# A change to a kernel

A Trainium2 kernel in Tile. Each change is traced through the code before it is run; then its result is given, and at the end why.

## The inputs

From the reference program:

~~~python
D_MODEL = 1024
BATCH = 1
SEQ = 1024
DEPTH = 1
D_HEAD = 64
A_WIDTH = D_MODEL // 4
B_HEADS = (D_MODEL // 2) // D_HEAD
B_WIDTH = B_HEADS * D_HEAD
C_WIDTH = D_MODEL // 4
D_MIX = A_WIDTH + B_WIDTH + C_WIDTH
SPLIT_SIZES = (A_WIDTH, A_WIDTH, A_WIDTH,
               B_WIDTH, B_WIDTH, B_WIDTH,
               C_WIDTH, C_WIDTH)
IN_COLS = sum(SPLIT_SIZES)
DILATED_BRANCHES = ((128, 1), (512, 4), (2048, 16))
BLK = 128
NUM_BUCKETS = 32
MAX_DISTANCE = 2048
SHORT_CONV = 3
CONFORMER_CONV = 31
FFN_CONV = 3
D_FF = ((8 * D_MODEL // 3 + 127) // 128) * 128
EPS = 1e-6
NEG = -1e30
kernel_name = 'hybrid_shortconv_dilatedattn_conformer_trunk'
_drawn_inputs = setup_inputs
def setup_inputs(seed: int = 0) -> dict:
    key = jax.random.key(seed)
    ks = jax.random.split(key, 20)
    f32 = jnp.float32
    def nrm(k, shape, scale):
        return jax.random.normal(k, shape, f32) * scale
    return {
        'x': nrm(ks[0], (BATCH, SEQ, D_MODEL), 1.0),
        'norm_mix_g': 1.0 + nrm(ks[1], (DEPTH, D_MODEL), 0.02),
        'w_in': nrm(ks[2], (DEPTH, D_MODEL, IN_COLS), D_MODEL ** -0.5),
        'conv_a_w': nrm(ks[3], (DEPTH, SHORT_CONV, A_WIDTH), SHORT_CONV ** -0.5),
        'conv_c_w': nrm(ks[4], (DEPTH, CONFORMER_CONV, C_WIDTH), CONFORMER_CONV ** -0.5),
        'conv_c_b': nrm(ks[5], (DEPTH, C_WIDTH), 0.02),
        'ln_c_g': 1.0 + nrm(ks[6], (DEPTH, C_WIDTH), 0.02),
        'ln_c_b': nrm(ks[7], (DEPTH, C_WIDTH), 0.02),
        'out_norm_g': 1.0 + nrm(ks[8], (DEPTH, D_MIX), 0.02),
        'w_out': nrm(ks[9], (DEPTH, D_MIX, D_MODEL), D_MIX ** -0.5),
        'norm_ffn_g': 1.0 + nrm(ks[10], (DEPTH, D_MODEL), 0.02),
        'w_up': nrm(ks[11], (DEPTH, D_MODEL, 2 * D_FF), D_MODEL ** -0.5),
        'conv_f_w': nrm(ks[12], (DEPTH, FFN_CONV, 2 * D_FF), FFN_CONV ** -0.5),
        'w_down': nrm(ks[13], (DEPTH, D_FF, D_MODEL), D_FF ** -0.5),
        'rel_bias': nrm(ks[14], (NUM_BUCKETS, B_HEADS), 0.5),
        'final_g': 1.0 + nrm(ks[15], (D_MODEL,), 0.02),
    }
def setup_inputs(seed=0):
    import zlib
    import numpy as np
    out = dict(_drawn_inputs(seed))
    spreads = {}
    factors = {'conv_c_b': 3.675,
     'ln_c_g': 5.919,
     'ln_c_b': 7.292,
     'out_norm_g': 3.947,
     'norm_ffn_g': 5.157,
     'final_g': 2.867}
    for name, (base, spread) in spreads.items():
        noise = np.random.default_rng([zlib.crc32(name.encode()), seed]).standard_normal(out[name].shape)
        drawn = base * np.exp(spread * noise) if base else spread * noise
        out[name] = __import__('jax').numpy.asarray(drawn.astype(out[name].dtype))
    for name, factor in factors.items():
        out[name] = (out[name] * factor).astype(out[name].dtype)
    return out
~~~

## The kernel

This version passes the check below. Parts that the changes do not touch are left out, as marked.

~~~python
from contextlib import ExitStack
import math
import numpy as np
import concourse.bass as bass
import concourse.tile as tile
from concourse import mybir
F32 = mybir.dt.float32
F32R = mybir.dt.float32r
AF = mybir.ActivationFunctionType
ALU = mybir.AluOpType
P = 128
S = 1024
D = 1024
KT = D // P
TT = S // P
NH = 8
DFF = 2816
FT = DFF // P
EPS = 1e-6
NB = 32
MAXD = 2048
L = 1152
OFF = {}
# ... lines 24 to 28 left out
NPAR = _o
def body(tc, x_t, par, cst, rel, oneh, nlnc, wc, w_cols, wv, w_out, w_up, w_down, out):
    nc = tc.nc
    es = ExitStack()
    V, A, G, T = nc.vector, nc.scalar, nc.gpsimd, nc.tensor
    def pool(name, side=None, space=None, bufs=1):
        kw = dict(name=name, bufs=bufs)
        if space is not None:
            kw["space"] = space
        if side is not None:
            kw["side"] = side
        if space != bass.MemoryType.DRAM:
            kw["reuse_waits"] = "tile"
        cm = tc.tile_pool(**kw)
        return cm, cm.__enter__()
    def close(*cms):
        for cm in cms:
            cm.__exit__(None, None, None)
    PS = bass.MemoryType.PSUM
# ... lines 48 to 50 left out
    c_const, const = pool("const", "left")
    c_w, wp = pool("w", "right")
    def f(ap):
        return ap.bitcast(F32)
    def split(src, hi, lo, lo_eng, g=None):
        if g is None:
            A.copy(hi, src)
            lo_eng.tensor_tensor(out=lo, in0=src, in1=f(hi), op=ALU.subtract)
        else:
            A.activation(out=hi, in_=src, func=AF.Copy, scale=g)
            V.scalar_tensor_tensor(out=lo, in0=src, scalar=g, in1=f(hi),
                                        op0=ALU.mult, op1=ALU.subtract)
    def load_w(src, pl=None, lo_eng=None):
        pl = pl or wp
        raw = wp.tile([P, 1024], F32, name="w_raw", tag="w_raw", bufs=2)
        nc.sync.dma_start(out=raw, in_=src)
        nb = 2 if pl is wp else 3
        hi = pl.tile([P, 1024], F32R, name="w_hi", tag="w_hi", bufs=nb)
        lo = pl.tile([P, 1024], F32R, name="w_lo", tag="w_lo", bufs=nb)
        split(raw, hi, lo, lo_eng or G)
        return hi, lo
    def mm3(ps, whi, wlo, xhi, xlo, start, stop):
        T.matmul(ps, whi, xhi, start=start, stop=False)
        T.matmul(ps, whi, xlo, start=False, stop=False)
        T.matmul(ps, wlo, xhi, start=False, stop=stop)
    pr = const.tile([P, NPAR], F32, name="pr")
    nc.scalar.dma_start(out=pr, in_=par)
    ident = const.tile([P, P], F32, name="ident")
    nc.scalar.dma_start(out=ident, in_=cst)
    ones = const.tile([P, 1], F32, name="ones")
    V.memset(ones, 1.0)
    def col(name, i):
        return pr[:, OFF[name] + i:OFF[name] + i + 1]
    def stat_cols(psum, sq_tiles, scale, eps, nt, pl, tag="mm"):
        st = psum.tile([P, 8], F32, name="st_ps", tag=tag)
        for t in range(nt):
            for i, q in enumerate(sq_tiles):
                T.matmul(st[:, t:t + 1], q[:, t * P:(t + 1) * P], ones,
                         start=(i == 0), stop=(i == len(sq_tiles) - 1))
        c = pl.tile([P, 8], F32, name="st_c", tag="st_c", bufs=4)
        if eps is None:
            V.tensor_scalar(out=c[:, :nt], in0=st[:, :nt], scalar1=scale, scalar2=None, op0=ALU.mult)
        else:
            V.tensor_scalar(out=c[:, :nt], in0=st[:, :nt], scalar1=scale, scalar2=eps,
                            op0=ALU.mult, op1=ALU.add)
            A.activation(out=c[:, :nt], in_=c[:, :nt], func=AF.Sqrt)
            V.reciprocal(out=c[:, :nt], in_=c[:, :nt])
        return c
    n_scr = [0]
    def bcast_rows(psum, c, nrow, pl, tag="mm"):
        tp = psum.tile([P, P], F32, name="tr_ps", tag=tag)
        T.transpose(out=tp[:nrow, :], in_=c[:, :nrow], identity=ident)
        r = pl.tile([16, P], F32, name="tr_r", tag="tr_r", bufs=2)
        V.tensor_copy(r[:nrow], tp[:nrow, :])
        n_scr[0] += 1
        d = dr.tile([nrow, P], F32, name=f"scr{n_scr[0]}")
        nc.sync.dma_start(out=d, in_=r[:nrow])
        return d
    def bcast(psum, c, dst, tag="mm"):
        d = bcast_rows(psum, c, 8, const, tag)
        nc.sync.dma_start(out=dst, in_=d.rearrange("(o a) b -> o (a b)", o=1).broadcast_to([P, S]))
    c_mm, mm = pool("mm", space=PS, bufs=4)
    def mmt(name):
        return mm.tile([P, 1024], F32, name=name, tag="mm")
    c_y, yp = pool("y", "right")
    yb = [yp.tile([P, S], F32, name=f"yb{i}") for i in range(4)]
    c_x, xp = pool("xg", "right")
    xh = [xp.tile([P, S], F32R, name=f"xh{k}") for k in range(KT)]
    xl = [xp.tile([P, S], F32R, name=f"xl{k}") for k in range(KT)]
    r1b = xp.tile([P, S], F32, name="r1b")
    c_a0, a0 = pool("a0", "left")
    c_ev, ev = pool("ev", "left")
    yc = [ev.tile([P, S], F32, name=f"yc{i}") for i in range(2)]
    def evt(name):
        return ev.tile([P, 1054], F32, name=name, tag="ev", bufs=6)
    acc = evt("acc")
    grp = [mmt(f"c{i}") for i in range(3)]
    grp_mm = []
    def group(k, hi, lo):
        for i in range(3):
            b = (k % 2) * 384 + i * P
            for h in range(2):
                hs = slice(h * 512, (h + 1) * 512)
                mm3(grp[i][:, hs], hi[:, b:b + P], lo[:, b:b + P], xh[k][:, hs], xl[k][:, hs],
                    k == 0, k == KT - 1)
    for k in range(KT):
        if k % 2 == 0:
            raw = wp.tile([P, 1024], F32, name="w_raw", tag="w_raw", bufs=2)
            nc.sync.dma_start(out=raw[:, :768].rearrange("p (b c) -> p b c", b=2),
                              in_=wc[k:k + 2].rearrange("b p c -> p b c"))
            hi = wp.tile([P, 1024], F32R, name="w_hi", tag="w_hi", bufs=2)
            lo = wp.tile([P, 1024], F32R, name="w_lo", tag="w_lo", bufs=2)
            split(raw[:, :768], hi[:, :768], lo[:, :768], G)
        xr = yb[k] if k < 4 else (yc[k - 4] if k < 6 else a0.tile([P, S], F32, name="g", tag="g", bufs=2))
        nc.sync.dma_start(out=xr, in_=x_t[k * P:(k + 1) * P, :])
        split(xr, xh[k], xl[k], V, col("g1", k))
        sq = acc if k == 0 else evt("sq")
        A.activation(out=sq[:, :S], in_=xr, func=AF.Square)
# ... lines 149 to 155 left out
        if k == 7:
            r1c = stat_cols(mm, [acc], 1.0 / D, EPS, 8, const)
            r1col = const.tile([P, 8], F32, name="r1col")
            V.tensor_copy(r1col, r1c)
            bcast(mm, r1col, r1b)
            for q in grp_mm:
                group(*q)
    def proj(i, name):
        hi, lo = load_w(w_cols[i])
        ps = mmt(name)
        for k in range(KT):
            for h in range(2):
                hs = slice(h * 512, (h + 1) * 512)
                ks = slice(k * P, (k + 1) * P)
                mm3(ps[:, hs], hi[:, ks], lo[:, ks], xh[k][:, hs], xl[k][:, hs], k == 0, k == KT - 1)
        return ps
    u = [evt("u0"), None]
    PADC = 30
    def c_val(i, ps):
        G.memset(u[i][:, :PADC], 0.0)
        V.tensor_tensor(out=u[i][:, PADC:PADC + S], in0=ps, in1=r1b, op=ALU.mult)
    def c_gate(i, ps):
        t = evt("gt")
        V.tensor_tensor(out=t[:, :S], in0=ps, in1=r1b, op=ALU.mult)
        A.activation(out=t[:, :S], in_=t[:, :S], func=AF.Sigmoid)
        V.tensor_tensor(out=u[i][:, PADC:PADC + S], in0=u[i][:, PADC:PADC + S], in1=t[:, :S], op=ALU.mult)
    def c_conv(i, taps):
        for j in taps:
            if j == 30:
                A.activation(out=yc[i], in_=u[i][:, PADC:PADC + S], func=AF.Identity,
                             scale=col("cwc", 30 * 2 + i), bias=col("cbc", i))
            else:
                V.scalar_tensor_tensor(out=yc[i], in0=u[i][:, j:j + S], scalar=col("cwc", j * 2 + i), in1=yc[i],
                                       op0=ALU.mult, op1=ALU.add)
# ... lines 190 to 195 left out
    vd = dr.tile([TT, P, NH * P], F32, name="vd")
    vps = [mmt(f"v{i}") for i in range(4)]
    for k in range(KT):
        if k % 2 == 0:
            raw = wp.tile([P, 1024], F32, name="w_raw", tag="w_raw", bufs=2)
            nc.sync.dma_start(out=raw.rearrange("p (b c) -> p b c", b=2),
                              in_=wv[k:k + 2].rearrange("b p c -> p b c"))
            hi = wp.tile([P, 1024], F32R, name="w_hi", tag="w_hi", bufs=2)
            lo = wp.tile([P, 1024], F32R, name="w_lo", tag="w_lo", bufs=2)
# ... lines 205 to 211 left out
    NFREE = 30
    for i, j in conv[:NFREE]:
        c_conv(i, (j,))
    for t0 in range(0, TT, 2):
        vts = []
        for t in (t0, t0 + 1):
            pv = vps[t0 // 2][:, (t % 2) * 512:(t % 2) * 512 + 512].rearrange("p (h c) -> p h c", c=64)
            vt = ev.tile([P, 8, 2, 64], F32R, name="vt", tag="fr", bufs=6)
# ... lines 220 to 225 left out
    def conv_rest(n):
        with tc.issue_after(vlast.ins):
            for i, j in conv[cpos[0]:cpos[0] + n]:
                c_conv(i, (j,))
        cpos[0] += n
    cpos = [NFREE]
    fs = dr.tile([NH, P, L], F32, name="fs")
    rel_t = evt("rel_t")[:, :P]
    V.memset(rel_t, 0.0)
    nc.scalar.dma_start(out=rel_t[:NB, :NH], in_=rel)
    def bias_strips():
        for lo_, w in ((0, 512), (512, 512), (1024, 128)):
            fps = mmt("fps")
            oq = evt("oq")
            nc.scalar.dma_start(out=oq[:, :w], in_=oneh[:, lo_:lo_ + w])
            nc.scalar.dma_start(out=oq[:NH, 512:512 + w], in_=nlnc[:, lo_:lo_ + w])
            T.matmul(fps[:, :w], rel_t, oq[:, :w], start=True, stop=True)
            V.scalar_tensor_tensor(out=oq[:NH, 512:512 + w], in0=fps[:NH, :w], scalar=-1.0,
                                   in1=oq[:NH, 512:512 + w], op0=ALU.mult, op1=ALU.add)
            nc.scalar.dma_start(out=fs[:, :, lo_:lo_ + w],
                                in_=oq[:NH, 512:512 + w].rearrange("h (o l) -> h o l", o=1).broadcast_to([NH, P, w]))
    def sumsq(tiles, pl_tile):
        a = pl_tile("ss_a")
        for i, t in enumerate(tiles):
            if i == 0:
                A.activation(out=a[:, :S], in_=t, func=AF.Square)
            else:
                s = pl_tile("ss_s")
                A.activation(out=s[:, :S], in_=t, func=AF.Square)
                V.tensor_tensor(out=a[:, :S], in0=a[:, :S], in1=s[:, :S], op=ALU.add)
        return a
    qk = [dr.tile([2, P, S], F32, name=f"qk{i}") for i in range(8)]
    def proj_qk(i, pos, tmp=None):
        ps = proj(pos, "qk")
        t = tmp[0] if tmp else evt("qt")
        if i < 4:
            V.scalar_tensor_tensor(out=t[:, :S], in0=ps, scalar=-0.125, in1=r1b, op0=ALU.mult, op1=ALU.mult)
        else:
            V.tensor_tensor(out=t[:, :S], in0=ps, in1=r1b, op=ALU.mult)
        if tmp:
            hi, lo = tmp[1:]
        else:
            hi = ev.tile([P, S], F32R, name="q_hi", tag="fr", bufs=6)
            lo = ev.tile([P, S], F32R, name="q_lo", tag="fr", bufs=6)
        split(t[:, :S], hi, lo, V)
        nc.sync.dma_start(out=qk[i][0], in_=f(hi))
        nc.sync.dma_start(out=qk[i][1], in_=f(lo))
    yd = [dr.tile([P, S], F32, name=f"yd{i}") for i in range(4)]
    def a_gate(i):
        t = evt("ah")
        V.tensor_tensor(out=t[:, :S], in0=proj(1 + 3 * i, "ah"), in1=r1b, op=ALU.mult)
        G.tensor_tensor(out=t[:, :S], in0=t[:, :S], in1=r1b, op=ALU.mult)
        return t
    def a_conv(i, t):
        pd = evt("pd")
        G.memset(pd[:, :2], 0.0)
        V.tensor_tensor(out=pd[:, 2:2 + S], in0=proj(2 + 3 * i, "ac"), in1=t[:, :S], op=ALU.mult)
        A.activation(out=t[:, :S], in_=pd[:, 2:2 + S], func=AF.Copy, scale=col("cwa", 2 * 2 + i))
        for j in (1, 0):
            V.scalar_tensor_tensor(out=t[:, :S], in0=pd[:, j:j + S], scalar=col("cwa", j * 2 + i),
                                   in1=t[:, :S], op0=ALU.mult, op1=ALU.add)
        G.tensor_tensor(out=t[:, :S], in0=t[:, :S], in1=r1b, op=ALU.mult)
    def a_out(i, t):
        V.tensor_tensor(out=yb[i], in0=proj(3 + 3 * i, "ab"), in1=t[:, :S], op=ALU.mult)
    def group_norm(ys, ids, a):
        c = stat_cols(mm, [a], 1.0 / 256, EPS, 8, const)
        rb = evt("gn_r")
        bcast(mm, c, rb[:, :S])
        for y_, i in zip(ys, ids):
            V.scalar_tensor_tensor(out=y_, in0=y_, scalar=col("gout", i), in1=rb[:, :S],
                                   op0=ALU.mult, op1=ALU.mult)
            nc.sync.dma_start(out=yd[i % 4], in_=y_)
# ... lines 298 to 300 left out
    a_conv(0, t0)
# ... lines 302 to 304 left out
    lna = evt("ln_a")
    V.tensor_tensor(out=lna[:, :S], in0=yc[0], in1=yc[1], op=ALU.add)
    t1 = a_gate(1)
    a_conv(1, t1)
    a_out(1, t1)
    c = stat_cols(mm, [lna], 1.0 / 256, None, 8, const)
    lnm = evt("ln_m")
    bcast(mm, c, lnm[:, :S])
    aa = sumsq(yb[:2], evt)
    proj_qk(0, 7)
    group_norm(yb[:2], (0, 1), aa)
    for i in (0, 1):
        V.tensor_tensor(out=yc[i], in0=yc[i], in1=lnm[:, :S], op=ALU.subtract)
    a = sumsq(yc, evt)
    proj_qk(4, 8)
    bias_strips()
    c = stat_cols(mm, [a], 1.0 / 256, EPS, 8, const)
    lnr = evt("ln_r")
    bcast(mm, c, lnr[:, :S])
    for i in (0, 1):
        V.scalar_tensor_tensor(out=yc[i], in0=yc[i], scalar=col("lng", i), in1=lnr[:, :S],
                               op0=ALU.mult, op1=ALU.mult)
        A.activation(out=yc[i], in_=yc[i], func=AF.Silu, bias=col("lnb", i))
    ac = sumsq(yc, evt)
    proj_qk(1, 9)
    proj_qk(5, 10, (yb[2], yb[3].bitcast(F32R), yb[2].bitcast(F32R)))
    group_norm(yc, (6, 7), ac)
    close(c_ev, c_mm)
    c_a1, a1 = pool("a1", "left")
    c_ps, psS = pool("psS", space=PS, bufs=1)
    c_ps2, psL = pool("psL", space=PS, bufs=1)
    c_pt, psT = pool("psT", space=PS, bufs=2)
    c_pv, psV = pool("psV", space=PS, bufs=2)
    c_pf, psF = pool("psF", space=PS, bufs=1)
    def load_head(h):
        j, s = h // 2, (h % 2) * 64
        sa = a0.tile([P, S], F32R, name="sa", tag="sa", bufs=2)
        sb = a0.tile([P, S], F32R, name="sb", tag="sb", bufs=2)
        sm = a0.tile([P, S], F32R, name="sm", tag="sm", bufs=2)
        g = a0.tile([P, S], F32, name="g", tag="g", bufs=2)
        vv = a0.tile([P, TT, P], F32R, name="vv", tag="vv", bufs=2)
        for dst, src in ((sa, qk[j][0:1]), (sb, qk[j][1:2])):
            G.dma_start(out=dst, in_=src[:, s:s + 64, :].broadcast_to([2, 64, S]))
        G.dma_start(out=sm, in_=qk[4 + j][:, s:s + 64, :])
        fv = fs[h].rearrange("p l -> (p l)")[127:127 + P * (L - 1)].rearrange("(p l) -> p l", p=P)
        nc.sync.dma_start(out=g, in_=fv[:, :S])
        G.dma_start(out=vv, in_=vd[:, :, h * P:(h + 1) * P].rearrange("t p c -> p t c"))
        return sa, sb, sm, g, vv
    NPT = 3
    pth = [a1.tile([P, 4 * P], F32R, name=f"pth{i}") for i in range(NPT)]
    ptl = [a1.tile([P, 4 * P], F32R, name=f"ptl{i}") for i in range(NPT)]
    NPZ = 2
    pzh = [a1.tile([P, 4 * P], F32R, name=f"pzh{i}") for i in range(NPZ)]
    pzl = [a1.tile([P, 4 * P], F32R, name=f"pzl{i}") for i in range(NPZ)]
# ... lines 359 to 361 left out
    den = [a1.tile([P, 16], F32, name=f"den{j}") for j in range(4)]
    mn = a1.tile([P, 64], F32, name="mn")
    SEG = {0: [256], 1: [256], 2: [384], 3: [512], 4: [512, 256], 5: [512, 256], 6: [512, 384], 7: [512, 512]}
    heads = {0: load_head(0), 1: load_head(1)}
    def score(h, qi):
        sa, sb, sm, g, _ = heads[h]
        n = (qi + 1) * P
        if qi < 4:
            ps = psS.tile([P, 512], F32, name="s_ps", tag="s_ps")
        else:
            ps = psL.tile([P, 1024], F32, name="l_ps", tag="l_ps")
        o = 0
        for w in SEG[qi]:
            T.matmul(ps[:, o:o + w], sa[:, qi * P:(qi + 1) * P], sm[:, o:o + w], start=True, stop=False)
            T.matmul(ps[:, o:o + w], sb[:, qi * P:(qi + 1) * P], sm[:, o:o + w], start=False, stop=True)
            o += w
        p = a1.tile([P, (qi // 2 + 1) * 256], F32, name=f"p{qi // 2}", tag=f"p{qi // 2}", bufs=2)
        ix = h * 8 + qi
        m0 = 896 - P * qi
        V.tensor_tensor_reduce(out=p[:, :n], in0=ps[:, :n], in1=g[:, m0:m0 + n], op0=ALU.add, op1=ALU.min,
                               scale=1.0, scalar=3e38, accum_out=mn[:, ix:ix + 1])
        dc = (h % 2) * 8 + qi
        A.activation(out=p[:, :n], in_=p[:, :n], func=AF.Exp, scale=-1.0, bias=mn[:, ix:ix + 1],
                     accum_out=den[h // 2][:, dc:dc + 1])
        return p
    pvt = {}
    def t_chunk(h, pi, k0):
        p0, p1 = prob.get((h, 2 * pi)), prob.get((h, 2 * pi + 1))
        last = k0 == 2 * pi
        bl = [(p0, k0), (p1, k0)] + ([] if last else [(p0, k0 + 1)]) + [(p1, k0 + 1)]
        tp = psT.tile([P, 512], F32, name="t_ps", tag="t_ps")
        for i, (p, kj) in enumerate(bl):
            T.transpose(out=tp[:, i * P:(i + 1) * P], in_=p[:, kj * P:(kj + 1) * P], identity=ident)
        n = len(bl) * P
        if last:
            i = cnt["pz"] % NPZ
            cnt["pz"] += 1
            th, tl, o = pzh[i], pzl[i], P
        else:
            i = cnt["pt"] % NPT
            cnt["pt"] += 1
            th, tl, o = pth[i], ptl[i], 0
        A.copy(th[:, o:o + n], tp[:, :n])
        V.tensor_tensor(out=tl[:, o:o + n], in0=tp[:, :n], in1=f(th[:, o:o + n]), op=ALU.subtract)
        return h, pi, k0, th, tl
    def pv_chunk(h, pi, k0, th, tl):
        nk = 2 * pi + 2
        last = k0 == 2 * pi
        if pi % 2 == 0 and k0 == 0:
            pvt[h] = psV.tile([P, 512], F32, name="pv_ps", tag="pv_ps")
        ov = pvt[h][:, (pi % 2) * 256:(pi % 2) * 256 + 256]
        vv = heads[h][4]
        for kj in (k0, k0 + 1):
            w = vv[:, kj, :]
            for ii, t in enumerate((th, tl)):
                if not last:
                    r = t[:, (kj - k0) * 256:(kj - k0) * 256 + 256]
                elif kj == k0:
                    r = t[:, P:3 * P]
                else:
                    z = t[:, :P]
                    r = bass.AP(tensor=z.tensor, offset=z.offset, ap=[z.ap[0], [3 * P, 2], [1, P]])
                T.matmul(ov, w, r, start=(kj == 0 and ii == 0), stop=(kj == nk - 1 and ii == 1))
        if pi % 2 == 1 and last:
            pv = pvt[h]
            s, o = (0, 64) if h % 2 == 0 else (64, 0)
            tmp = a1.tile([P, 512], F32, name="pv_t", tag="pv_t", bufs=2)
            A.copy(tmp[s:s + 64, :], pv[o:o + 64, :])
            hs = slice((pi // 2) * 512, (pi // 2) * 512 + 512)
            V.tensor_tensor(out=yb[h // 2][s:s + 64, hs], in0=pv[s:s + 64, :], in1=tmp[s:s + 64, :], op=ALU.add)
            if pi == 3 and h % 2 == 1:
                finish_pair(h // 2)
    def pair_den(j):
        V.reciprocal(out=den[j], in_=den[j])
        d = bcast_rows(psT, den[j], 16, const, tag="t_ps")
        rb = a1.tile([P, S], F32, name="rden", tag="rden", bufs=1)
        for z in range(2):
            nc.sync.dma_start(out=rb[z * 64:(z + 1) * 64, :],
                              in_=d[z * 8:(z + 1) * 8].rearrange("(o a) b -> o (a b)", o=1).broadcast_to([64, S]))
        return rb
    def finish_pair(j):
        V.tensor_tensor(out=yb[j], in0=yb[j], in1=rden.pop(j), op=ALU.mult)
    rden = {}
    def more_qk():
        for i, pos in ((2, 11), (6, 12), (3, 13), (7, 14)):
            whi, wlo = load_w(w_cols[pos])
            for h in range(2):
                hs = slice(h * 512, (h + 1) * 512)
                ps = psF.tile([P, 512], F32, name="f_ps", tag="f_ps")
                for k in range(KT):
                    ks = slice(k * P, (k + 1) * P)
                    mm3(ps, whi[:, ks], wlo[:, ks], xh[k][:, hs], xl[k][:, hs], k == 0, k == KT - 1)
                    yield 1
                t = a1.tile([P, 512], F32, name="f_t", tag="f_t", bufs=1)
                if i < 4:
                    V.scalar_tensor_tensor(out=t, in0=ps, scalar=-0.125, in1=r1b[:, hs], op0=ALU.mult, op1=ALU.mult)
                else:
                    V.tensor_tensor(out=t, in0=ps, in1=r1b[:, hs], op=ALU.mult)
                hi = a1.tile([P, 512], F32R, name="f_hi", tag="f_hi", bufs=1)
                lo = a1.tile([P, 512], F32R, name="f_lo", tag="f_lo", bufs=1)
                split(t, hi, lo, G)
                nc.sync.dma_start(out=qk[i][0][:, hs], in_=f(hi))
                nc.sync.dma_start(out=qk[i][1][:, hs], in_=f(lo))
    fill = more_qk()
    fill_done = []
    yh, yl = [None] * 8, [None] * 8
    later = {}
    def post_a():
        later["yhl"], yp2 = pool("yhl", "right")
        for i in range(8):
            yh[i] = yp2.tile([P, S], F32R, name=f"yh{i}")
            yl[i] = yp2.tile([P, S], F32R, name=f"yl{i}")
        for i in (6, 7, 0, 1):
            t = wp.tile([P, 1024], F32, name="w_raw", tag="w_raw", bufs=2)
            nc.sync.dma_start(out=t, in_=yd[i % 4])
            yield
            split(t, yh[i], yl[i], V)
            yield
    def filler(n):
        for _ in range(n):
            if next(fill, 0) == 0:
                fill_done.append(1)
                return
    prob = {}
    chunks = [(h, pi, k0) for h in range(NH) for pi in range(4) for k0 in range(0, 2 * pi + 2, 2)]
    AHEAD, LAG = 3, 2
    due = {}
    for i, (h, pi, k0) in enumerate(chunks):
# ... lines 490 to 492 left out
    def emit_scores(i):
        for h, qi in due.get(i, ()):
            prob[h, qi] = score(h, qi)
    emit_scores(-1)
    pend = []
    post = None
    NF = 64
    done = 0
    for i, ch in enumerate(chunks):
        emit_scores(i)
        want = min(NF, (i + 1) * 3 // 2)
        filler((want - done + 1) // 2)
        pend.append(t_chunk(*ch))
        if ch[1:] == (3, 6) and ch[0] % 2 == 1:
            rden[ch[0] // 2] = pair_den(ch[0] // 2)
        filler((want - done) - (want - done + 1) // 2)
        done = want
        if i == 45:
            filler(1)
            close(c_x)
            post = post_a()
        if len(pend) > LAG:
            pv_chunk(*pend.pop(0))
        if i % 10 == 3 and 10 < i < 70:
            heads[i // 10 + 1] = load_head(i // 10 + 1)
        if post is not None and i % 2:
            next(post, None)
    for q in pend:
        pv_chunk(*q)
        next(post, None)
    for _ in post:
        pass
    close(c_pf, c_pv, c_pt, c_ps2, c_ps)
    c_mm, mm = pool("mm3", space=PS, bufs=4)
    close(c_a1, c_a0)
    c_h, hp = pool("h2", "left")
    hh_ = [hp.tile([P, S], F32R, name=f"hh{k}") for k in range(KT)]
    hl_ = [hp.tile([P, S], F32R, name=f"hl{k}") for k in range(KT)]
    r2b = hp.tile([P, S], F32, name="r2b")
    c_e3, e3 = pool("e3", "left")
    rbb = e3.tile([P, S], F32, name="rbb")
    acc2 = e3.tile([P, S], F32, name="acc2")
    def out_mm(ps, w, ks):
        for k in ks:
            for h in range(2):
                hs = slice(h * 512, (h + 1) * 512)
                kk = slice(k * P, (k + 1) * P)
                mm3(ps[:, hs], w[0][:, kk], w[1][:, kk], yh[k][:, hs], yl[k][:, hs],
                    k == ks[0], k == ks[-1])
    AC, BB = (6, 7, 0, 1), (2, 3, 4, 5)
    wo = {d: load_w(w_out[d]) for d in (0, 1)}
    pac, pbb = {}, {}
    for d in (0, 1):
        pac[d] = mmt("oac")
        out_mm(pac[d], wo[d], AC)
    for j in range(4):
        split(yb[j], yh[2 + j], yl[2 + j], V, col("gout", 2 + j))
    ssb = None
    for j in range(4):
        s_ = e3.tile([P, S], F32, name="sq2", tag="sq2", bufs=2)
        A.activation(out=s_, in_=yb[j], func=AF.Square)
        if ssb is None:
            ssb = s_
        else:
            V.tensor_tensor(out=ssb, in0=ssb, in1=s_, op=ALU.add)
    x2d = [dr.tile([P, S], F32, name=f"x2d{d}") for d in range(8)]
    for d in range(8):
        if d > 1:
            wo[d] = load_w(w_out[d])
            pac[d] = mmt("oac")
            out_mm(pac[d], wo[d], AC)
        pbb[d] = mmt("obb")
        out_mm(pbb[d], wo[d], BB)
        if d == 0:
            st = stat_cols(mm, [ssb], 1.0 / 512, EPS, 8, const)
            bcast(mm, st, rbb)
        xr = e3.tile([P, S], F32, name="xr2", tag="xr2", bufs=2)
        nc.sync.dma_start(out=xr, in_=x_t[d * P:(d + 1) * P, :])
        xb = e3.tile([P, S], F32, name="xb2", tag="xb2", bufs=1)
        V.tensor_tensor(out=xb, in0=pbb[d], in1=rbb, op=ALU.mult)
        V.tensor_tensor(out=xr, in0=pac[d], in1=xr, op=ALU.add)
        V.tensor_tensor(out=xr, in0=xr, in1=xb, op=ALU.add)
        nc.sync.dma_start(out=x2d[d], in_=xr)
        split(xr, hh_[d], hl_[d], V, col("g2", d))
        if d == 0:
            A.activation(out=acc2, in_=xr, func=AF.Square)
        else:
            sq = e3.tile([P, S], F32, name="sq2", tag="sq2", bufs=2)
            A.activation(out=sq, in_=xr, func=AF.Square)
            V.tensor_tensor(out=acc2, in0=acc2, in1=sq, op=ALU.add)
    close(c_e3, later["yhl"], c_y)
    c_act, ap_ = pool("act", "right")
    act = [ap_.tile([P, S], F32, name=f"act{j}") for j in range(FT)]
    c_ea, eap = pool("ea", "right")
    c_u, up = pool("u", "left")
    NU = 2
    ut = [up.tile([P, S + 2], F32, name=f"ut{i}") for i in range(NU)]
# ... lines 590 to 592 left out
    def up_mm(ps, w, k):
        for h in range(2):
            hs = slice(h * 512, (h + 1) * 512)
            kk = slice(k * P, (k + 1) * P)
            mm3(ps[:, hs], w[0][:, kk], w[1][:, kk], hh_[k][:, hs], hl_[k][:, hs], k == 0, k == KT - 1)
    def up_post(ps, m):
        t = ut[iu[0] % NU]
        iu[0] += 1
        V.tensor_tensor(out=t[:, 2:], in0=ps, in1=r2b, op=ALU.mult)
        c = up.tile([P, S], F32, name="cv", tag="cv", bufs=2)
        A.activation(out=c, in_=t[:, 2:], func=AF.Copy, scale=col("cwf", 2 * 44 + m))
        for j in (1, 0):
            V.scalar_tensor_tensor(out=c, in0=t[:, j:j + S], scalar=col("cwf", j * 44 + m), in1=c,
                                   op0=ALU.mult, op1=ALU.add)
        return c
    for j in range(FT):
        wg, wl_ = load_w(w_up[2 * j]), load_w(w_up[2 * j + 1])
        pg, pl_ = mmt("pg"), mmt("pl")
        if j == 0:
            for k in range(KT):
                up_mm(pg, wg, k)
                up_mm(pl_, wl_, k)
            c = stat_cols(mm, [acc2], 1.0 / D, EPS, 8, const)
            bcast(mm, c, r2b)
        else:
            for k in range(KT):
                up_mm(pg, wg, k)
            for k in range(KT):
                up_mm(pl_, wl_, k)
        cg = up_post(pg, j)
        A.activation(out=cg, in_=cg, func=AF.Silu)
        cv = up_post(pl_, FT + j)
        V.tensor_tensor(out=act[j], in0=cg, in1=cv, op=ALU.mult)
    close(c_u, c_h, c_mm)
    c_dn, dn = pool("dn", "left")
    c_dp, dps = pool("dps", space=PS)
    LAG = 3
    NBUF = LAG + 1
    def wd_tiles(kt, h):
        hs = slice(h * 512, (h + 1) * 512)
        raw = wp.tile([P, D], F32, name="w_raw", tag="w_raw", bufs=2)
        nc.sync.dma_start(out=raw, in_=w_down[kt * P:(kt + 1) * P, :])
        early = h == 0 and kt < 2
        pl, tg, nb = (wp, "w", 2) if early else (dn, "wd", NBUF)
        wh = pl.tile([P, D], F32R, name=f"{tg}_hi", tag=f"{tg}_hi", bufs=nb)
        wl = pl.tile([P, D], F32R, name=f"{tg}_lo", tag=f"{tg}_lo", bufs=nb)
        split(raw, wh, wl, V if kt % 4 == 3 or early else G)
        pl, nb = (eap, 1) if h == 0 and kt == 0 else (dn, NBUF)
        ah = pl.tile([P, 512], F32R, name="a_hi", tag="a_hi", bufs=nb)
        al = pl.tile([P, 512], F32R, name="a_lo", tag="a_lo", bufs=nb)
        split(act[kt][:, hs], ah, al, V)
        return wh, wl, ah, al
    def finalize(h, x3, acc3):
        hs = slice(h * 512, (h + 1) * 512)
        st = dps.tile([P, 512], F32, name="st3", tag="d_ps7")
        for t in range(4):
            T.matmul(st[:, t:t + 1], acc3[:, t * P:(t + 1) * P], ones, start=True, stop=True)
        c = const.tile([P, 8], F32, name="st_c", tag="st_c", bufs=4)
        V.tensor_scalar(out=c[:, :4], in0=st[:, :4], scalar1=1.0 / D, scalar2=EPS, op0=ALU.mult, op1=ALU.add)
        A.activation(out=c[:, :4], in_=c[:, :4], func=AF.Sqrt)
        V.reciprocal(out=c[:, :4], in_=c[:, :4])
        rp = dps.tile([P, 512], F32, name="rp3", tag="d_ps7")
        for t in range(4):
            T.matmul(rp[:, t * P:(t + 1) * P], c[:, t:t + 1].broadcast_to([P, P]), ident, start=True, stop=True)
        r3 = dn.tile([P, 512], F32, name="r3", tag="r3", bufs=1)
# ... lines 658 to 662 left out
    for h in range(2):
        hs = slice(h * 512, (h + 1) * 512)
        ps = {}
        tiles = {}
        def dmm(d, kt):
            if d not in ps:
                ps[d] = dps.tile([P, 512], F32, name=f"d_ps{d}", tag=f"d_ps{d}")
            wh, wl, ah, al = tiles[kt]
            ds = slice(d * P, (d + 1) * P)
            mm3(ps[d], wh[:, ds], wl[:, ds], ah, al, kt == 0, kt == FT - 1)
# ... lines 673 to 686 left out
        acc3 = dn.tile([P, 512], F32, name="acc3", tag="acc3", bufs=2)
        for d in range(8):
            for kt in range(FT - LAG, FT):
                dmm(d, kt)
            t = dn.tile([P, 512], F32, name=f"x3_{d}", tag=f"x3_{d}")
# ... lines 692 to 695 left out
            else:
                sq = dn.tile([P, 512], F32, name="sq3", tag="sq3", bufs=2)
# ... lines 698 to 705 left out
def _consts():
    d = 1023 - np.arange(L)
    dd = np.maximum(d, 0)
    me = NB // 2
    big = me + (np.log(np.maximum(dd, 1) / me) / math.log(MAXD / me) * (NB - me)).astype(np.int64)
    bucket = np.where(dd < me, dd, np.minimum(big, NB - 1))
    oneh = np.zeros((P, L), np.float32)
    oneh[bucket, np.arange(L)] = 1.0
    c = ((d <= 128).astype(int) + ((d % 4 == 0) & (d <= 512)) + (d % 16 == 0)) * (d >= 0)
    nl = np.where(c > 0, -np.log(np.maximum(c, 1)), 1e30).astype(np.float32)
    return oneh, np.ascontiguousarray(np.broadcast_to(nl, (NH, L)))
def _layout(x, norm_mix_g, w_in, conv_a_w, conv_c_w, conv_c_b, ln_c_g, ln_c_b, out_norm_g, w_out,
            norm_ffn_g, w_up, conv_f_w, w_down, rel_bias, final_g):
    asc = np.ascontiguousarray
    def cols(v):
        v = np.asarray(v)
        n = v.shape[-1] // P
        return v.reshape(-1, n, P).transpose(2, 0, 1).reshape(P, -1)
    par = np.concatenate([cols(a) for a in (norm_mix_g[0], out_norm_g[0], norm_ffn_g[0], final_g, conv_a_w[0],
                                            conv_c_w[0], conv_c_b[0], ln_c_g[0], ln_c_b[0], conv_f_w[0])], axis=1)
    def tiles(w):
        n = w.shape[1] // P
        return w.reshape(KT, P, n, P).transpose(2, 1, 0, 3).reshape(n, P, KT * P)
    wi = np.asarray(w_in[0])
    t = tiles(wi)
    first = np.concatenate([wi[:, 2304:2432], wi[:, 2560:2688], wi[:, 2432:2560]], axis=1).reshape(KT, P, 384)
    order = [21] + [0, 4, 2, 1, 5, 3] + [6, 10, 7, 11, 8, 12, 9, 13]
    wu = tiles(np.asarray(w_up[0]))
    wu = wu.reshape(2, FT, P, 1024).transpose(1, 0, 2, 3).reshape(2 * FT, P, 1024)
    oneh, nlnc = _consts()
    return [asc(np.asarray(x)[0].T), asc(par), np.eye(P, dtype=np.float32), asc(rel_bias), oneh, nlnc,
            asc(first), asc(t[order]), asc(wi[:, 1792:2304].reshape(KT, P, 512)),
            asc(tiles(np.asarray(w_out[0]))), asc(wu), asc(w_down[0])]
def kernel(**inputs):
    import concourse.bacc as bacc
    from concourse.bass_utils import run_bass_kernel_spmd
    arrs = _layout(**{k: np.asarray(v) for k, v in inputs.items()})
    nc = bacc.Bacc("TRN2", target_bir_lowering=False, num_devices=1)
    arrays, aps = {}, []
    for i, a in enumerate(arrs):
        arrays[f"in{i}"] = a
        aps.append(nc.dram_tensor(f"in{i}", a.shape, mybir.dt.from_np(a.dtype), kind="ExternalInput").ap())
    aps.append(nc.dram_tensor("out_0_dram", (D, S), F32, kind="ExternalOutput").ap())
    with tile.TileContext(nc, schedule_with_timeline_sim=True) as tc:
        body(tc, *aps)
    r = run_bass_kernel_spmd(nc, [arrays], core_ids=[0])
    return np.ascontiguousarray(r.results[0]["out_0_dram"].T)[None]
~~~

## The check

Each version is built for the chip and then run in the instruction-level simulator with its race detector on. The run must end, and the outputs must be finite and agree with the reference within bounds. A version can fail by a data race, a semaphore race, a deadlock, NaN or inf, wrong values, a read of memory that it has not written, or a refusal by the build. The simulator fills memory that was never written with NaN and refuses most reads of bytes that still belong to an earlier tile. Tile gives a tile its slot at its first write; tiles of one tag take their slots in the order in which the code first writes them, while other ready work may be reordered; a deadlock over slots is found when the kernel is built.

## Change 1, to the kernel above

~~~diff
--- before.py
+++ after.py
@@ -81,13 +81,13 @@
     V.memset(ones, 1.0)
     def col(name, i):
         return pr[:, OFF[name] + i:OFF[name] + i + 1]
-    def stat_cols(psum, sq_tiles, scale, eps, nt, pl, tag="mm"):
+    def stat_mm(psum, sq, nt, tag="mm"):
         st = psum.tile([P, 8], F32, name="st_ps", tag=tag)
         for t in range(nt):
-            for i, q in enumerate(sq_tiles):
-                T.matmul(st[:, t:t + 1], q[:, t * P:(t + 1) * P], ones,
-                         start=(i == 0), stop=(i == len(sq_tiles) - 1))
-        c = pl.tile([P, 8], F32, name="st_c", tag="st_c", bufs=4)
+            T.matmul(st[:, t:t + 1], sq[:, t * P:(t + 1) * P], ones, start=True, stop=True)
+        return st
+    def stat_fin(st, scale, eps, nt):
+        c = const.tile([P, 8], F32, name="st_c", tag="st_c", bufs=4)
         if eps is None:
             V.tensor_scalar(out=c[:, :nt], in0=st[:, :nt], scalar1=scale, scalar2=None, op0=ALU.mult)
         else:
@@ -106,9 +106,10 @@
         d = dr.tile([nrow, P], F32, name=f"scr{n_scr[0]}")
         nc.sync.dma_start(out=d, in_=r[:nrow])
         return d
+    def row_to(d, dst):
+        nc.sync.dma_start(out=dst, in_=d.rearrange("(o a) b -> o (a b)", o=1).broadcast_to([P, S]))
     def bcast(psum, c, dst, tag="mm"):
-        d = bcast_rows(psum, c, 8, const, tag)
-        nc.sync.dma_start(out=dst, in_=d.rearrange("(o a) b -> o (a b)", o=1).broadcast_to([P, S]))
+        row_to(bcast_rows(psum, c, 8, const, tag), dst)
     c_mm, mm = pool("mm", space=PS, bufs=4)
     def mmt(name):
         return mm.tile([P, 1024], F32, name=name, tag="mm")
@@ -154,12 +155,13 @@
                 group(*q)
             grp_mm = []
         if k == 7:
-            r1c = stat_cols(mm, [acc], 1.0 / D, EPS, 8, const)
+            r1c = stat_fin(stat_mm(mm, acc, 8), 1.0 / D, EPS, 8)
             r1col = const.tile([P, 8], F32, name="r1col")
             V.tensor_copy(r1col, r1c)
             bcast(mm, r1col, r1b)
             for q in grp_mm:
                 group(*q)
+    hooks = {}
     def proj(i, name):
         hi, lo = load_w(w_cols[i])
         ps = mmt(name)
@@ -168,7 +170,17 @@
                 hs = slice(h * 512, (h + 1) * 512)
                 ks = slice(k * P, (k + 1) * P)
                 mm3(ps[:, hs], hi[:, ks], lo[:, ks], xh[k][:, hs], xl[k][:, hs], k == 0, k == KT - 1)
+            for fn in hooks.pop(k, ()):
+                fn()
         return ps
+    def hook(k, fn):
+        hooks.setdefault(k, []).append(fn)
+    def stat_hook(sq, scale, eps, k0, k1, then):
+        box = {}
+        def first():
+            box["c"] = stat_fin(stat_mm(mm, sq, 8), scale, eps, 8)
+        hook(k0, first)
+        hook(k1, lambda: then(bcast_rows(mm, box["c"], 8, const)))
     u = [evt("u0"), None]
     PADC = 30
     def c_val(i, ps):
@@ -233,17 +245,16 @@
     rel_t = evt("rel_t")[:, :P]
     V.memset(rel_t, 0.0)
     nc.scalar.dma_start(out=rel_t[:NB, :NH], in_=rel)
-    def bias_strips():
-        for lo_, w in ((0, 512), (512, 512), (1024, 128)):
-            fps = mmt("fps")
-            oq = evt("oq")
-            nc.scalar.dma_start(out=oq[:, :w], in_=oneh[:, lo_:lo_ + w])
-            nc.scalar.dma_start(out=oq[:NH, 512:512 + w], in_=nlnc[:, lo_:lo_ + w])
-            T.matmul(fps[:, :w], rel_t, oq[:, :w], start=True, stop=True)
-            V.scalar_tensor_tensor(out=oq[:NH, 512:512 + w], in0=fps[:NH, :w], scalar=-1.0,
-                                   in1=oq[:NH, 512:512 + w], op0=ALU.mult, op1=ALU.add)
-            nc.scalar.dma_start(out=fs[:, :, lo_:lo_ + w],
-                                in_=oq[:NH, 512:512 + w].rearrange("h (o l) -> h o l", o=1).broadcast_to([NH, P, w]))
+    def bias_strip(lo_, w):
+        fps = mmt("fps")
+        oq = evt("oq")
+        nc.scalar.dma_start(out=oq[:, :w], in_=oneh[:, lo_:lo_ + w])
+        nc.scalar.dma_start(out=oq[:NH, 512:512 + w], in_=nlnc[:, lo_:lo_ + w])
+        T.matmul(fps[:, :w], rel_t, oq[:, :w], start=True, stop=True)
+        V.scalar_tensor_tensor(out=oq[:NH, 512:512 + w], in0=fps[:NH, :w], scalar=-1.0,
+                               in1=oq[:NH, 512:512 + w], op0=ALU.mult, op1=ALU.add)
+        nc.scalar.dma_start(out=fs[:, :, lo_:lo_ + w],
+                            in_=oq[:NH, 512:512 + w].rearrange("h (o l) -> h o l", o=1).broadcast_to([NH, P, w]))
     def sumsq(tiles, pl_tile):
         a = pl_tile("ss_a")
         for i, t in enumerate(tiles):
@@ -287,17 +298,11 @@
         G.tensor_tensor(out=t[:, :S], in0=t[:, :S], in1=r1b, op=ALU.mult)
     def a_out(i, t):
         V.tensor_tensor(out=yb[i], in0=proj(3 + 3 * i, "ab"), in1=t[:, :S], op=ALU.mult)
-    def group_norm(ys, ids, a):
-        c = stat_cols(mm, [a], 1.0 / 256, EPS, 8, const)
-        rb = evt("gn_r")
-        bcast(mm, c, rb[:, :S])
-        for y_, i in zip(ys, ids):
-            V.scalar_tensor_tensor(out=y_, in0=y_, scalar=col("gout", i), in1=rb[:, :S],
-                                   op0=ALU.mult, op1=ALU.mult)
-            nc.sync.dma_start(out=yd[i % 4], in_=y_)
     conv_rest(7)
     t0 = a_gate(0)
     conv_rest(6)
+    for k, (lo_, w) in ((1, (0, 512)), (3, (512, 512)), (5, (1024, 128))):
+        hook(k, lambda lo_=lo_, w=w: bias_strip(lo_, w))
     a_conv(0, t0)
     conv_rest(6)
     a_out(0, t0)
@@ -306,29 +311,35 @@
     V.tensor_tensor(out=lna[:, :S], in0=yc[0], in1=yc[1], op=ALU.add)
     t1 = a_gate(1)
     a_conv(1, t1)
+    lnm = evt("ln_m")
+    stat_hook(lna, 1.0 / 256, None, 0, 2, lambda d: row_to(d, lnm[:, :S]))
     a_out(1, t1)
-    c = stat_cols(mm, [lna], 1.0 / 256, None, 8, const)
-    lnm = evt("ln_m")
-    bcast(mm, c, lnm[:, :S])
     aa = sumsq(yb[:2], evt)
-    proj_qk(0, 7)
-    group_norm(yb[:2], (0, 1), aa)
     for i in (0, 1):
         V.tensor_tensor(out=yc[i], in0=yc[i], in1=lnm[:, :S], op=ALU.subtract)
     a = sumsq(yc, evt)
+    def norm_a(d):
+        rb = evt("gn_r")
+        row_to(d, rb[:, :S])
+        for i in (0, 1):
+            V.scalar_tensor_tensor(out=yb[i], in0=yb[i], scalar=col("gout", i), in1=rb[:, :S],
+                                   op0=ALU.mult, op1=ALU.mult)
+            nc.sync.dma_start(out=yd[i], in_=yb[i])
+    stat_hook(aa, 1.0 / 256, EPS, 4, 6, norm_a)
+    proj_qk(0, 7)
+    lnr = evt("ln_r")
+    stat_hook(a, 1.0 / 256, EPS, 0, 2, lambda d: row_to(d, lnr[:, :S]))
     proj_qk(4, 8)
-    bias_strips()
-    c = stat_cols(mm, [a], 1.0 / 256, EPS, 8, const)
-    lnr = evt("ln_r")
-    bcast(mm, c, lnr[:, :S])
     for i in (0, 1):
         V.scalar_tensor_tensor(out=yc[i], in0=yc[i], scalar=col("lng", i), in1=lnr[:, :S],
                                op0=ALU.mult, op1=ALU.mult)
         A.activation(out=yc[i], in_=yc[i], func=AF.Silu, bias=col("lnb", i))
+        nc.sync.dma_start(out=yd[2 + i], in_=yc[i])
     ac = sumsq(yc, evt)
     proj_qk(1, 9)
+    rcd = []
+    stat_hook(ac, 1.0 / 256, EPS, 3, 5, rcd.append)
     proj_qk(5, 10, (yb[2], yb[3].bitcast(F32R), yb[2].bitcast(F32R)))
-    group_norm(yc, (6, 7), ac)
     close(c_ev, c_mm)
     c_a1, a1 = pool("a1", "left")
     c_ps, psS = pool("psS", space=PS, bufs=1)
@@ -462,26 +473,54 @@
                 split(t, hi, lo, G)
                 nc.sync.dma_start(out=qk[i][0][:, hs], in_=f(hi))
                 nc.sync.dma_start(out=qk[i][1][:, hs], in_=f(lo))
-    fill = more_qk()
-    fill_done = []
     yh, yl = [None] * 8, [None] * 8
+    xp2 = []
     later = {}
-    def post_a():
-        later["yhl"], yp2 = pool("yhl", "right")
-        for i in range(8):
-            yh[i] = yp2.tile([P, S], F32R, name=f"yh{i}")
-            yl[i] = yp2.tile([P, S], F32R, name=f"yl{i}")
-        for i in (6, 7, 0, 1):
+    AC, BB = (6, 7, 0, 1), (2, 3, 4, 5)
+    def load_half(i):
+        raw = wp.tile([P, 1024], F32, name="w_raw", tag="w_raw", bufs=2)
+        nc.sync.dma_start(out=raw[:, :512], in_=w_out[i])
+        whi = wp.tile([P, 1024], F32R, name="w_hi", tag="w_hi", bufs=2)
+        wlo = wp.tile([P, 1024], F32R, name="w_lo", tag="w_lo", bufs=2)
+        split(raw[:, :512], whi[:, :512], wlo[:, :512], G)
+        return whi, wlo
+    def out_ac():
+        close(c_x)
+        later["xp"], px = pool("xp", "right")
+        later["yac"], pa = pool("yac", "right")
+        for i in AC:
+            yh[i] = pa.tile([P, S], F32R, name=f"yh{i}")
+            yl[i] = pa.tile([P, S], F32R, name=f"yl{i}")
+        rcb = pa.tile([P, S], F32, name="rcb")
+        row_to(rcd[0], rcb)
+        for d in range(8):
+            xp2.append(px.tile([P, S], F32, name=f"xp{d}"))
+            nc.sync.dma_start(out=xp2[d], in_=x_t[d * P:(d + 1) * P, :])
+        for i in AC:
             t = wp.tile([P, 1024], F32, name="w_raw", tag="w_raw", bufs=2)
             nc.sync.dma_start(out=t, in_=yd[i % 4])
-            yield
+            if i >= 6:
+                V.scalar_tensor_tensor(out=t, in0=t, scalar=col("gout", i), in1=rcb, op0=ALU.mult, op1=ALU.mult)
             split(t, yh[i], yl[i], V)
-            yield
+            for _ in range(5):
+                yield 0
+        for d in range(8):
+            whi, wlo = load_half(2 * d)
+            for h in range(2):
+                hs = slice(h * 512, (h + 1) * 512)
+                ps = psF.tile([P, 512], F32, name="f_ps", tag="f_ps")
+                for n, k in enumerate(AC):
+                    ks = slice(n * P, (n + 1) * P)
+                    mm3(ps, whi[:, ks], wlo[:, ks], yh[k][:, hs], yl[k][:, hs], n == 0, n == 3)
+                    yield 1
+                V.tensor_tensor(out=xp2[d][:, hs], in0=ps, in1=xp2[d][:, hs], op=ALU.add)
+    def both():
+        yield from more_qk()
+        yield from out_ac()
+    fill = both()
     def filler(n):
         for _ in range(n):
-            if next(fill, 0) == 0:
-                fill_done.append(1)
-                return
+            next(fill, None)
     prob = {}
     chunks = [(h, pi, k0) for h in range(NH) for pi in range(4) for k0 in range(0, 2 * pi + 2, 2)]
     AHEAD, LAG = 3, 2
@@ -495,33 +534,23 @@
             prob[h, qi] = score(h, qi)
     emit_scores(-1)
     pend = []
-    post = None
-    NF = 64
     done = 0
     for i, ch in enumerate(chunks):
         emit_scores(i)
-        want = min(NF, (i + 1) * 3 // 2)
+        want = (i + 1) * 3 // 2 if i < 43 else 64 + (i - 42) * 2
         filler((want - done + 1) // 2)
         pend.append(t_chunk(*ch))
         if ch[1:] == (3, 6) and ch[0] % 2 == 1:
             rden[ch[0] // 2] = pair_den(ch[0] // 2)
         filler((want - done) - (want - done + 1) // 2)
         done = want
-        if i == 45:
-            filler(1)
-            close(c_x)
-            post = post_a()
         if len(pend) > LAG:
             pv_chunk(*pend.pop(0))
         if i % 10 == 3 and 10 < i < 70:
             heads[i // 10 + 1] = load_head(i // 10 + 1)
-        if post is not None and i % 2:
-            next(post, None)
     for q in pend:
         pv_chunk(*q)
-        next(post, None)
-    for _ in post:
-        pass
+    filler(1000)
     close(c_pf, c_pv, c_pt, c_ps2, c_ps)
     c_mm, mm = pool("mm3", space=PS, bufs=4)
     close(c_a1, c_a0)
@@ -530,22 +559,13 @@
     hl_ = [hp.tile([P, S], F32R, name=f"hl{k}") for k in range(KT)]
     r2b = hp.tile([P, S], F32, name="r2b")
     c_e3, e3 = pool("e3", "left")
+    close(later["yac"])
+    c_yb, ybp = pool("ybl", "right")
     rbb = e3.tile([P, S], F32, name="rbb")
     acc2 = e3.tile([P, S], F32, name="acc2")
-    def out_mm(ps, w, ks):
-        for k in ks:
-            for h in range(2):
-                hs = slice(h * 512, (h + 1) * 512)
-                kk = slice(k * P, (k + 1) * P)
-                mm3(ps[:, hs], w[0][:, kk], w[1][:, kk], yh[k][:, hs], yl[k][:, hs],
-                    k == ks[0], k == ks[-1])
-    AC, BB = (6, 7, 0, 1), (2, 3, 4, 5)
-    wo = {d: load_w(w_out[d]) for d in (0, 1)}
-    pac, pbb = {}, {}
-    for d in (0, 1):
-        pac[d] = mmt("oac")
-        out_mm(pac[d], wo[d], AC)
     for j in range(4):
+        yh[2 + j] = ybp.tile([P, S], F32R, name=f"yh{2 + j}")
+        yl[2 + j] = ybp.tile([P, S], F32R, name=f"yl{2 + j}")
         split(yb[j], yh[2 + j], yl[2 + j], V, col("gout", 2 + j))
     ssb = None
     for j in range(4):
@@ -556,31 +576,37 @@
         else:
             V.tensor_tensor(out=ssb, in0=ssb, in1=s_, op=ALU.add)
     x2d = [dr.tile([P, S], F32, name=f"x2d{d}") for d in range(8)]
+    def ob_post(d, ps):
+        xb = e3.tile([P, S], F32, name="xb2", tag="xb2", bufs=2)
+        V.tensor_tensor(out=xb, in0=ps, in1=rbb, op=ALU.mult)
+        G.tensor_tensor(out=xb, in0=xb, in1=xp2[d], op=ALU.add)
+        nc.sync.dma_start(out=x2d[d], in_=xb)
+        split(xb, hh_[d], hl_[d], V, col("g2", d))
+        if d == 0:
+            A.activation(out=acc2, in_=xb, func=AF.Square)
+        else:
+            sq = e3.tile([P, S], F32, name="sq2", tag="sq2", bufs=2)
+            A.activation(out=sq, in_=xb, func=AF.Square)
+            V.tensor_tensor(out=acc2, in0=acc2, in1=sq, op=ALU.add)
+    wait = []
     for d in range(8):
-        if d > 1:
-            wo[d] = load_w(w_out[d])
-            pac[d] = mmt("oac")
-            out_mm(pac[d], wo[d], AC)
-        pbb[d] = mmt("obb")
-        out_mm(pbb[d], wo[d], BB)
-        if d == 0:
-            st = stat_cols(mm, [ssb], 1.0 / 512, EPS, 8, const)
-            bcast(mm, st, rbb)
-        xr = e3.tile([P, S], F32, name="xr2", tag="xr2", bufs=2)
-        nc.sync.dma_start(out=xr, in_=x_t[d * P:(d + 1) * P, :])
-        xb = e3.tile([P, S], F32, name="xb2", tag="xb2", bufs=1)
-        V.tensor_tensor(out=xb, in0=pbb[d], in1=rbb, op=ALU.mult)
-        V.tensor_tensor(out=xr, in0=pac[d], in1=xr, op=ALU.add)
-        V.tensor_tensor(out=xr, in0=xr, in1=xb, op=ALU.add)
-        nc.sync.dma_start(out=x2d[d], in_=xr)
-        split(xr, hh_[d], hl_[d], V, col("g2", d))
-        if d == 0:
-            A.activation(out=acc2, in_=xr, func=AF.Square)
-        else:
-            sq = e3.tile([P, S], F32, name="sq2", tag="sq2", bufs=2)
-            A.activation(out=sq, in_=xr, func=AF.Square)
-            V.tensor_tensor(out=acc2, in0=acc2, in1=sq, op=ALU.add)
-    close(c_e3, later["yhl"], c_y)
+        whi, wlo = load_half(2 * d + 1)
+        ps = mmt("ob")
+        for n, k in enumerate(BB):
+            ks = slice(n * P, (n + 1) * P)
+            for h in range(2):
+                hs = slice(h * 512, (h + 1) * 512)
+                mm3(ps[:, hs], whi[:, ks], wlo[:, ks], yh[k][:, hs], yl[k][:, hs], n == 0, n == 3)
+            if d == 1 and n == 0:
+                stb = stat_fin(stat_mm(mm, ssb, 8), 1.0 / 512, EPS, 8)
+            if d == 1 and n == 2:
+                bcast(mm, stb, rbb)
+        wait.append((d, ps))
+        if d > 0:
+            for q in wait:
+                ob_post(*q)
+            wait = []
+    close(c_e3, c_yb, later["xp"], c_y)
     c_act, ap_ = pool("act", "right")
     act = [ap_.tile([P, S], F32, name=f"act{j}") for j in range(FT)]
     c_ea, eap = pool("ea", "right")
@@ -605,6 +631,11 @@
             V.scalar_tensor_tensor(out=c, in0=t[:, j:j + S], scalar=col("cwf", j * 44 + m), in1=c,
                                    op0=ALU.mult, op1=ALU.add)
         return c
+    def up_tail(j, pg, pl_):
+        cg = up_post(pg, j)
+        A.activation(out=cg, in_=cg, func=AF.Silu)
+        cv = up_post(pl_, FT + j)
+        V.tensor_tensor(out=act[j], in0=cg, in1=cv, op=ALU.mult)
     for j in range(FT):
         wg, wl_ = load_w(w_up[2 * j]), load_w(w_up[2 * j + 1])
         pg, pl_ = mmt("pg"), mmt("pl")
@@ -612,17 +643,20 @@
             for k in range(KT):
                 up_mm(pg, wg, k)
                 up_mm(pl_, wl_, k)
-            c = stat_cols(mm, [acc2], 1.0 / D, EPS, 8, const)
-            bcast(mm, c, r2b)
+            st2 = stat_fin(stat_mm(mm, acc2, 8), 1.0 / D, EPS, 8)
         else:
             for k in range(KT):
                 up_mm(pg, wg, k)
+                if j == 1 and k == 0:
+                    bcast(mm, st2, r2b)
+            if j == 1:
+                up_tail(0, *hold)
             for k in range(KT):
                 up_mm(pl_, wl_, k)
-        cg = up_post(pg, j)
-        A.activation(out=cg, in_=cg, func=AF.Silu)
-        cv = up_post(pl_, FT + j)
-        V.tensor_tensor(out=act[j], in0=cg, in1=cv, op=ALU.mult)
+        if j == 0:
+            hold = pg, pl_
+        else:
+            up_tail(j, pg, pl_)
     close(c_u, c_h, c_mm)
     c_dn, dn = pool("dn", "left")
     c_dp, dps = pool("dps", space=PS)
@@ -733,9 +767,11 @@
     wu = tiles(np.asarray(w_up[0]))
     wu = wu.reshape(2, FT, P, 1024).transpose(1, 0, 2, 3).reshape(2 * FT, P, 1024)
     oneh, nlnc = _consts()
+    wo = tiles(np.asarray(w_out[0])).reshape(KT, P, KT, P)[:, :, [6, 7, 0, 1, 2, 3, 4, 5], :]
+    wo = wo.reshape(KT, P, 2, 512).transpose(0, 2, 1, 3).reshape(2 * KT, P, 512)
     return [asc(np.asarray(x)[0].T), asc(par), np.eye(P, dtype=np.float32), asc(rel_bias), oneh, nlnc,
             asc(first), asc(t[order]), asc(wi[:, 1792:2304].reshape(KT, P, 512)),
-            asc(tiles(np.asarray(w_out[0]))), asc(wu), asc(w_down[0])]
+            asc(wo), asc(wu), asc(w_down[0])]
 def kernel(**inputs):
     import concourse.bacc as bacc
     from concourse.bass_utils import run_bass_kernel_spmd
~~~

### Trace

1. The hunks, in order.
 - `stat_cols` becomes `stat_mm` (tag "mm") plus `stat_fin` (const tag "st_c", bufs 4). `bcast` is split into `bcast_rows` and `row_to`.
 - `proj` gains `hooks`, run after a k step, and `stat_hook` is added.
 - `bias_strips` becomes `bias_strip`, hooked into `a_conv(0)`. `group_norm` goes; `norm_a`, `rcd` and unnormalised stores of yc to yd[2], yd[3] replace it.
 - `post_a` becomes `out_ac` inside the filler, with pools "xp" and "yac" on the right, tag f_ps, and `load_half` on the w_* tags. The `want` schedule changes.
 - The output projection becomes BB only, with pool "ybl" and `ob_post`; xb2 gets bufs 2 and xr2 goes.
 - The up projection delays the j=0 tail. `_layout` reorders w_out into [16, 128, 512].

2. `stat_mm`/`stat_fin`. Every old call passed a single tile, so `start=True, stop=True` is the same arithmetic. All 8 columns are written before `st[:, :nt]` is read. `pl` was `const` in every printed call. `box["c"]` is set at k0 < k1 in each use (0/2, 4/6, 0/2, 3/5). Closed.

3. Could hooks fire in the wrong `proj`, or hit a PSUM group in flight? `hooks.pop(k, ())` empties each entry, and each registration directly precedes its `proj`. The open group's `ps` is a [128,1024] fp32 tile, two banks; `st`, `tr_ps` and `fps` are other slots of the tag, hence other banks. The Trainium skill's PSUM page limits `first_mm`'s clear to the bank of its output, so the pause does not disturb `ps`. Four slots cover ps, st and tr. Closed.

4. Bias strips inside `a_conv(0)`: are six "ev" slots enough? In the printed code u0, u1, rel_t, t0 and pd are live, and pd's `G.memset` comes before the hooks. That is 5, and oq is the sixth. The second oq waits for the first oq's matmul, V op and store to `fs`, none of which needs pd's later write or a new "ev" slot. The convs left over read u and write yc, so they do not block it. Lines 190-195 and 205-211 are left out; no printed line shows another ev tile alive here. The default arguments `lo_=lo_, w=w` bind each strip. Strips 512+512+128 cover L=1152. No cycle.

5. Norm chain. lna is complete before `a_out(1)`'s hooks. `lnm` is first written by `row_to` at k=2, before `V.tensor_tensor(out=yc[i], ... in1=lnm...)`. `aa = sumsq(yb[:2], evt)` comes before `norm_a` rewrites yb. `a` is squared after the subtraction; its statistics run in `proj_qk(4, 8)` at k=0 and 2, and `lnr` is filled before its V use. Live ev tiles around `proj_qk(0, 7)`: aa, lnm, a, a temporary, then gn_r and qt, with lnm and the temporary already dying. First-write order is code order: gn_r, qt, lnr, qt. Closed.

6. C group: does normalisation happen exactly once? yc after Silu is stored to yd[2], yd[3]; `sumsq(yc)` gives ac, and `rcd.append` keeps the DRAM row. In `out_ac`, i=6,7 read `yd[i % 4]` = yd[2], yd[3] and multiply by `col("gout", i)` and rcb. i=0,1 read yd[0], yd[1], already scaled in `norm_a`. Once each.

7. Filler count. `more_qk` yields 4·2·8 = 64. At i=42, want = 43·3//2 = 64. At i=43, want = 66: the first `filler(1)` runs the last V op, split and stores, then `close(c_x)`. Head 4 loads at i=33 with want 51, past the 33rd resume that stores qk[2] and qk[6]'s predecessor. Correction: qk[2] is complete on resume 17 and qk[6] on resume 33, both before 51. Head 6 loads at i=53, after qk[3] and qk[7] are complete at i=43. `r1b` and xh have no reader after the close. Closed.

8. `out_ac` makes 20 pauses plus 8·2·4 = 64 matmul yields; about 74 resumes fall in the loop, and `filler(1000)` drains the rest before `close(c_pf, ...)`. f_ps has one slot: each next tile waits on `V.tensor_tensor(out=xp2[d][:, hs] ...)`, which needs only that PSUM tile and the x load. The PE then waits on work issued earlier. w_raw, w_hi and w_lo rotate by two, in code order. Slices stop at column 512, and only those were written. No cycle.

9. Space. xg was 16·4096 + 4096 = 69632. xp (32768) plus yac (8·4096 + 4096 = 36864) is 69632: equal during attention. After it, the worst reading keeps yac beside e3. Right: 24576+16384+32768+36864 = 110592; left above const: 69632 + 24576 (rbb, acc2, sq2·2, xb2·2) = 94208; sum 204800. Before: right 24576+16384+65536 = 106496, left 69632+28672 = 98304, sum 204800. const is unchanged, so the peak is the same. Right closes run yac; then ybl, xp, y: nested properly.

10. w_out order. `tiles` gives [d, p, kt, c]. The index [6,7,0,1,2,3,4,5] puts AC first, then BB; the reshape to (8,128,2,512) and transpose (0,2,1,3) gives row 2d = AC and 2d+1 = BB. `enumerate(AC)` and `enumerate(BB)` slice n·128 in that order. `load_half(2 * d)` and `load_half(2 * d + 1)` agree.

11. Output loop. ybl's yh[2..5] and yl[2..5] are written before the BB matmuls. d=0 leaves ps in `wait`; at d=1, ps, st and tr make four "mm" slots at most. `bcast(mm, stb, rbb)` is traced before `ob_post(0)`. ssb holds one sq2 slot until the statistics at d=1 n=0, before any `sq` in `ob_post`. The new `G.tensor_tensor` reads xb and xp2, both SBUF, so the skill's rule that GpSimd cannot touch PSUM is kept; V reads one PSUM operand. x enters once, through xp2. Closed.

12. Up projection: can the held pg and pl_ starve the tag? Slots: pg0, pl0, st2, pg1. tr_ps takes st2's slot after `stat_fin`'s read. `up_tail(0, *hold)` is traced before pl1's matmuls, and pl1 can take tr_ps's slot or one that the tail frees. r2b's DMA precedes `up_post` in code. w_hi's two slots free once pg0 and pl0 finish. No cycle.
 - acc2 is read after `close(c_e3)`, with ut opened in that space. The position of that read relative to the close and to ut's creation is as before, rbb and acc2 still come first in e3, and its statistics do not depend on the delayed tail. Lines 590-592 are left out. The delay moves the first printed full write of ut later than the acc2 read, so it adds no new conflict.

13. Names: no printed line still uses `stat_cols`, `group_norm`, `fill_done`, `post` or `yhl`. The end of `finalize` and the other omitted lines cannot be checked for them.

14. Weighing. No fault follows from the printed lines. The riskiest accesses are oq as a sixth ev tile in `a_conv(0)`, closed by its release through the `fs` store, and the held j=0 PSUM pair, closed by the order of `up_tail(0, *hold)` before `up_mm(pl_, wl_, k)`. The residual risk is a slot deadlock through lines left out. The forecast is a pass.

Verdict before the run: it passes the check (chance of passing: 82 in 100).

### Result

The version passed the check.

## Why change 1 passed

A near version read memory that it had not written, or went out of bounds:

~~~text
RuntimeError: Attempt to read data for sbuf tensor rbb_3653 (id: 390) accessed memory that's potentially conflicting with
  - qt_1395 (line 126, 
~~~

From that version to this one:

~~~diff
--- before.py
+++ after.py
@@ -577,4 +577,17 @@
             V.tensor_tensor(out=ssb, in0=ssb, in1=s_, op=ALU.add)
     x2d = [dr.tile([P, S], F32, name=f"x2d{d}") for d in range(8)]
+    def ob_post(d, ps):
+        xb = e3.tile([P, S], F32, name="xb2", tag="xb2", bufs=2)
+        V.tensor_tensor(out=xb, in0=ps, in1=rbb, op=ALU.mult)
+        G.tensor_tensor(out=xb, in0=xb, in1=xp2[d], op=ALU.add)
+        nc.sync.dma_start(out=x2d[d], in_=xb)
+        split(xb, hh_[d], hl_[d], V, col("g2", d))
+        if d == 0:
+            A.activation(out=acc2, in_=xb, func=AF.Square)
+        else:
+            sq = e3.tile([P, S], F32, name="sq2", tag="sq2", bufs=2)
+            A.activation(out=sq, in_=xb, func=AF.Square)
+            V.tensor_tensor(out=acc2, in0=acc2, in1=sq, op=ALU.add)
+    wait = []
     for d in range(8):
         whi, wlo = load_half(2 * d + 1)
@@ -585,19 +598,13 @@
                 hs = slice(h * 512, (h + 1) * 512)
                 mm3(ps[:, hs], whi[:, ks], wlo[:, ks], yh[k][:, hs], yl[k][:, hs], n == 0, n == 3)
-            if d == 2 and n == 0:
+            if d == 1 and n == 0:
+                stb = stat_fin(stat_mm(mm, ssb, 8), 1.0 / 512, EPS, 8)
+            if d == 1 and n == 2:
                 bcast(mm, stb, rbb)
-        if d == 1:
-            stb = stat_fin(stat_mm(mm, ssb, 8), 1.0 / 512, EPS, 8)
-        xb = e3.tile([P, S], F32, name="xb2", tag="xb2", bufs=2)
-        V.tensor_tensor(out=xb, in0=ps, in1=rbb, op=ALU.mult)
-        G.tensor_tensor(out=xb, in0=xb, in1=xp2[d], op=ALU.add)
-        nc.sync.dma_start(out=x2d[d], in_=xb)
-        split(xb, hh_[d], hl_[d], V, col("g2", d))
-        if d == 0:
-            A.activation(out=acc2, in_=xb, func=AF.Square)
-        else:
-            sq = e3.tile([P, S], F32, name="sq2", tag="sq2", bufs=2)
-            A.activation(out=sq, in_=xb, func=AF.Square)
-            V.tensor_tensor(out=acc2, in0=acc2, in1=sq, op=ALU.add)
+        wait.append((d, ps))
+        if d > 0:
+            for q in wait:
+                ob_post(*q)
+            wait = []
     close(c_e3, c_yb, later["xp"], c_y)
     c_act, ap_ = pool("act", "right")
~~~

The easiest place to break is `rbb`. `ob_post` reads it in `V.tensor_tensor(out=xb, in0=ps, in1=rbb, op=ALU.mult)`, and the one write of that tile is `bcast(mm, stb, rbb)`, which this change moves out of the first trip.

The passing version keeps the order with `wait.append((d, ps))` and `if d > 0:`. The d=0 product is held until d=1, whose trip issues `stat_fin` at n=0 and the broadcast at n=2; only then do both `ob_post` calls read `rbb`. Two held `ob` tiles plus `st_ps` and `tr_ps` fill the four "mm" slots exactly.

The near version multiplied by `rbb` inside trips d=0 and d=1, while its broadcast stood under `if d == 2 and n == 0:`. The first two reads therefore came, in code order, before any write. The message names a read of `rbb` whose bytes conflict with `qt`, an older tile of the "ev" tag; the read is likely the d=0 one, as the message names no instruction.

The deciding rule is the check's: most reads of bytes that still belong to an earlier tile are refused, and this V read of `rbb` is one of them. Waits follow the order in which the code writes and reads a tile, so a later write cannot feed an earlier read. Before the change, `if d == 0:` with `bcast(mm, st, rbb)` stood above the product.

On a chip. No chip run of this version is shown, and a pass in the simulator leaves that open.

The trace in hindsight. The forecast was right. Step 11 decided it: "`bcast(mm, stb, rbb)` is traced before `ob_post(0)`", with its count of four "mm" slots, which recounts correctly. Step 14 nevertheless ranked `oq` and the held `pg`, `pl_` pair as riskiest and left `rbb` out.

Step 12 is false where it says "The delay moves the first printed full write of ut later than the acc2 read": that write already came after it, since `stat_cols(mm, [acc2], ...)` preceded `up_post(pg, j)`.

Steps 4, 12 and 13 rested partly on left-out lines. The pass settles their doubts over "ev" slots, the held PSUM pair and leftover names, and shows that step 9's pools fit.

To carry over. When a statistic's broadcast is moved into a later trip of an unrolled loop, list every trip that reads the broadcast tile and check that each read is issued after the write, with PSUM slots enough for the results held back.
